# A change to a kernel

A Trainium2 kernel in Tile for eight cores. Each change is traced through the code before it is run; then its result is given, and at the end why.

## The inputs

From the reference program:

~~~python
D_MODEL = 1024
BATCH = 1
SEQ = 1024
DEPTH = 1
D_MIX = D_MODEL
D_ATTN = D_MIX // 2
D_POOL = D_MIX - D_ATTN
HEAD_DIM = 64
N_Q_HEADS = D_ATTN // HEAD_DIM
N_KV_HEADS = 2
Q_PER_KV = N_Q_HEADS // N_KV_HEADS
D_KV = N_KV_HEADS * HEAD_DIM
WINDOW = 128
BLOCK = 128
N_BUCKETS = 32
MAX_DISTANCE = 128
POOL_WINDOWS = (2, 4, 8, 16)
N_POOL_GROUPS = len(POOL_WINDOWS)
POOL_GROUP = D_POOL // N_POOL_GROUPS
D_IN = 2 * D_ATTN + 2 * D_KV + 2 * D_POOL
EPS = 1e-6
NEG = -1e30
CHUNK = 64
N_PREV_CHUNKS = 8
BAND_CHUNKS = N_PREV_CHUNKS + 1
N_HEADS = 16
D_ATTN_2 = N_HEADS * HEAD_DIM
D_CONV = D_MODEL
CONV_WIDTH = 3
MAX_REL = 256
D_FF = 4 * D_MODEL
N_BRANCHES = 2
NEG_INF = -1e30
_drawn_inputs = setup_float32
def setup_float32(seed=0):
    out = dict(first_inputs(seed))
    for name, value in second_inputs(seed + 1).items():
        if name != "x":
            out[name + "_2"] = value
    return out
def setup_float32(seed=0):
    import zlib
    import numpy as np
    out = dict(_drawn_inputs(seed))
    spreads = {}
    factors = {'attn_sink': 8.0,
     'q_norm_g_2': 8.0,
     'k_norm_g_2': 8.0,
     'rel_bias_2': 3.345,
     'conv_b_2': 7.381,
     'b_gate_2': 8.0}
    for name, (base, spread) in spreads.items():
        noise = np.random.default_rng([zlib.crc32(name.encode()), seed]).standard_normal(out[name].shape)
        drawn = base * np.exp(spread * noise) if base else spread * noise
        out[name] = __import__('jax').numpy.asarray(drawn.astype(out[name].dtype))
    for name, factor in factors.items():
        out[name] = (out[name] * factor).astype(out[name].dtype)
    return out
def setup_inputs():
    return {k: jnp.asarray(v).astype(jnp.bfloat16) for k, v in setup_float32(0).items()}
~~~

## The kernel

This version passes the check below.

~~~python
import math
import ml_dtypes
import numpy as np
import concourse.bass as bass
from concourse import mybir
from concourse.libnrt import PhysicalAddress, get_dma_mask_from_physical, logical_to_physical_core_id
BF = mybir.dt.bfloat16
F32 = mybir.dt.float32
ACT = mybir.ActivationFunctionType
ALU = mybir.AluOpType
AX = mybir.AxisListType
NEG = -1e30
EPS = 1e-6
CORES = ("core_a", "core_b", "hbm")
def input_shard_spec():
    return {
        "rel_bias_2": (CORES, None),
        "conv_w_2": (None, CORES),
        "conv_b_2": (CORES,),
        "w_up_2": (None, CORES),
        "w_down_2": (CORES, None),
    }
def _bucket(rel):
    n = np.abs(rel)
    nf = np.maximum(n, 1).astype(np.float64)
    large = 8 + np.floor(np.log(nf / 8) / math.log(16) * 8 + 1e-9).astype(np.int64)
    large = np.minimum(large, 15)
    return np.where(rel > 0, 16, 0) + np.where(n < 8, n, large)
def _onehot():
    t = np.zeros((33, 512), np.float32)
    for i in range(511):
        rel = i - 255
        if abs(rel) <= 128:
            t[int(_bucket(np.array(rel))), i] = 1.0
        else:
            t[32, i] = NEG
    return t.astype(ml_dtypes.bfloat16)
def _pool_mats():
    t = np.zeros((8, 144, 512), np.float32)
    for c in range(8):
        for g, w in enumerate((2, 4, 8, 16)):
            left = w // 2
            right = w - 1 - left
            for i in range(128):
                s = c * 128 + i
                lo, hi = max(s - left, 0), min(s + right + 1, 1024)
                for j in range(lo, hi):
                    t[c, j - c * 128 + 8, g * 128 + i] += 1.0 / (hi - lo)
                t[c, i + 8, g * 128 + i] -= 1.0
    return t.astype(ml_dtypes.bfloat16)
def _edge_mask():
    t = np.zeros((8, 128, 2), np.float32)
    t[0, :, 0] = -NEG
    t[7, :, 1] = -NEG
    return t
def _blob():
    return np.eye(128, dtype=np.float32).astype(ml_dtypes.bfloat16)
class _InOrder:
    def __init__(self, tc, eng, dep):
        self.tc, self.eng, self.dep, self.on, self.last = tc, eng, dep, False, None
    def __getattr__(self, name):
        fn = getattr(self.eng, name)
        def call(*args, **kw):
            i = fn(*args, **kw)
            if name not in ("dma_start", "partition_id") and hasattr(i, "ins"):
                if self.on and self.last is not None:
                    self.tc.add_manual_dep(i.ins, self.last, self.dep, reason="issue order")
                self.last = i.ins.name
            return i
        return call
def kernel(tc, ins, outs):
    nc = tc.nc
    issue_dep = mybir.DependencyInfo(mybir.DependencyClass.NoSync, mybir.DependencyReason.DATA)
    V, S, G, T = (_InOrder(tc, e, issue_dep) for e in (nc.vector, nc.scalar, nc.gpsimd, nc.tensor))
    SP = nc.sync
    def in_order(on):
        for e in (V, S, T):
            e.on = on
    groups = [list(range(8))]
    blob_d = nc.inline_tensor(_blob(), name="blob_c")
    oneh_d = nc.inline_tensor(_onehot(), name="oneh_c")
    emask_d = nc.inline_tensor(_edge_mask(), name="emask_c")
    cblob_d = nc.inline_tensor(_pool_mats(), name="cblob_c")
    sync_dep = mybir.DependencyInfo(mybir.DependencyClass.Sync, mybir.DependencyReason.DATA)
    def after(a, b):
        tc.add_manual_dep(a.ins, b.ins.name, sync_dep, reason="order")
    def behind(a, b):
        tc.add_manual_dep(a.ins, b.ins.name, issue_dep, reason="issue order")
        return a
    pid = SP.partition_id()
    gp = G.partition_id()
    x_in = ins["x"][0]
    w_in = ins["w_in"][0].rearrange("(k p) f -> p k f", p=128)
    w_in2 = ins["w_in_2"].rearrange("(k p) f -> p k f", p=128)
    w_gate = ins["w_gate_2"].rearrange("(k p) f -> p k f", p=128)
    from contextlib import ExitStack
    with ExitStack() as es:
        cst = es.enter_context(tc.sbuf_pool(name="cst", bufs=1))
        wp = es.enter_context(tc.sbuf_pool(name="wp", bufs=8))
        pool = {}
        def psum(name):
            if pool:
                pool["cm"].__exit__(None, None, None)
            pool["cm"] = tc.psum_pool(name=name, bufs=2, reuse_waits="tile")
            pool["ps"] = pool["cm"].__enter__()
            pool["mm"] = {"ps1": 3, "ps2": 4, "ps3": 8}[name]
        psum("ps1")
        b1cm = tc.sbuf_pool(name="b1", bufs=1)
        b1 = b1cm.__enter__()
        def mm(name="mm"):
            return pool["ps"].tile([128, 512], F32, name=name, tag="mm", bufs=pool["mm"])
        def big(name="S"):
            return pool["ps"].tile([128, 2, 512], F32, name=name, tag="S")
        def one(name="S1"):
            return pool["ps"].tile([128, 512], F32, name=name, tag="S1", bufs=4)
        uh = b1.tile([128, 512], BF, name="uh")
        V.memset(uh[:], 0.0)
        def warm(n):
            p = mm("warm")
            for _ in range(n):
                T.matmul(p[:], uh[:, 0:128], uh[:], start=True, stop=True)
        def trp(name="tr"):
            return pool["ps"].tile([128, 8, 128], BF, name=name, tag="mm", bufs=pool["mm"])
        def flat(ap):
            return ap.rearrange("p a b -> p (a b)")
        def skew(t, row, n):
            a = t[row:row + 1, :]
            return bass.AP(a.tensor, a.offset + 127, [list(a.ap[0]), [-1, 128], [1, n]])
        xb = [b1.tile([128, 1024], BF, name=f"x{j}") for j in (0, 2)]
        x_own = cst.tile([128, 1024], BF, name="x_own")
        xb.insert(1, x_own)
        blk = [(pid + 7) % 8, pid, (pid + 1) % 8]
        SP.dma_start(out=x_own[:], in_=x_in[bass.ds(pid * 128, 128), :])
        grow = b1.tile([65, 1024], BF, name="grow")
        S.dma_start(out=grow[0:1, :], in_=ins["pre_norm_g"][0:1, :])
        blob = cst.tile([128, 128], BF, name="blob")
        S.dma_start(out=blob[:], in_=blob_d[:])
        oneh = cst.tile([33, 512], BF, name="oneh")
        S.dma_start(out=oneh[:], in_=oneh_d[:])
        ident = blob[:, 0:128]
        relb = b1.tile([33, 8], BF, name="relb")
        V.memset(relb[32:33, :], 1.0)
        S.dma_start(out=relb[0:32, :], in_=ins["rel_bias"][:, :])
        G.dma_start(out=grow[32:33, :], in_=ins["post_norm_g"][0:1, :])
        G.dma_start(out=grow[64:65, :], in_=ins["norm1_g_2"].rearrange("(a f) -> a f", a=1))
        rows = b1.tile([28, 128], BF, name="rows")
        G.dma_start(out=rows[20:28, :], in_=ins["norm2_g_2"].rearrange("(k p) -> k p", p=128))
        sink = b1.tile([128, 8], BF, name="sink")
        G.dma_start(out=sink[:], in_=ins["attn_sink"][0:1, :].to_broadcast([128, 8]))
        em = b1.tile([128, 2], F32, name="em")
        G.dma_start(out=em[:], in_=emask_d[bass.ds(gp, 1), :, :].rearrange("a p c -> (a p) c"))
        for j in (0, 2):
            SP.dma_start(out=xb[j][:], in_=x_in[bass.ds(blk[j] * 128, 128), :])
        cblob = b1.tile([128, 512], BF, name="cblob")
        cblob2 = b1.tile([128, 512], BF, name="cblob2")
        V.memset(cblob2[:], 0.0)
        loads = []
        def load(out, in_, dep=None):
            d = SP.dma_start(out=out, in_=in_)
            if dep is not None:
                after(d, dep)
            elif len(loads) >= 3:
                after(d, loads[-3])
            loads.append(d)
            return d
        gTr, cTr, aTr = (cst.tile([128, 8, 128], BF, name=n) for n in ("gTr", "cTr", "aTr"))
        brow = grow[0:1, :]
        in0 = wp.tile([128, 8, 768], BF, name="in0", tag="w")
        for c in range(2):
            load(in0[:, c * 4:c * 4 + 4, 0:512], w_in[:, c * 4:c * 4 + 4, 0:512])
        load(in0[:, :, 512:768], w_in[:, :, 512:768])
        in1 = wp.tile([128, 8, 512], BF, name="in1", tag="w")
        load(in1[:, 0:4, :], w_in[:, 0:4, 1280:1792])
        in_order(True)
        ones = cst.tile([65, 128], BF, name="ones")
        V.memset(ones[:], 1.0)
        mhalf = cst.tile([128, 8], F32, name="mhalf")
        V.memset(mhalf[:], -0.5)
        actw = b1.tile([1, 1], F32, name="actw")
        S.activation(actw[:], mhalf[0:1, 0:1], ACT.Exp)
        pows = []
        def rstd_of(ss, n, d, name, pool):
            ms = pool.tile([128, n], F32, name=name + "ms")
            V.tensor_scalar(ms[:], ss, 1.0 / d, EPS, ALU.mult, ALU.add)
            r = pool.tile([128, n], F32, name=name + "r")
            pows.append(G.tensor_tensor(r[:], ms[:], mhalf[:, 0:n], ALU.pow))
            return r
        def bcast(i):
            ps_ = [one("pgb") for _ in range(2)]
            for n in range(2):
                T.matmul(ps_[n][:], ones[32 * i:32 * i + 1, :], grow[32 * i:32 * i + 1, n * 512:(n + 1) * 512], start=True, stop=True)
            return ps_
        def bcast_out(ps_, t, copy):
            for n in range(2):
                copy(t[:, n * 512:(n + 1) * 512], ps_[n][:])
            return t
        for _ in range(3):
            T.matmul(mm("warm")[:, 0:8], uh[:, 0:128], uh[:, 0:8], start=True, stop=True)
        for _ in range(3):
            T.matmul(one("warm")[:, 0:8], uh[:, 0:128], uh[:, 0:8], start=True, stop=True)
        gpre = bcast_out(bcast(0), b1.tile([128, 1024], BF, name="gpre"), lambda o, i: V.tensor_scalar(o, i, 32.0, None, ALU.mult))
        pe = mm("pe")
        T.matmul(pe[0:8, :], relb[:], oneh[:], start=True, stop=True)
        er1 = b1.tile([8, 512], BF, name="er1")
        warm(5)
        hT1 = b1.tile([128, 8, 384], BF, name="hT1")
        rr = {}
        ssb = b1.tile([128, 1], F32, name="ssb")
        for j in (1, 0, 2):
            ss = b1.tile([128, 1], F32, name=f"ss{j}")
            junk = b1.tile([128, 1024], BF, name=f"junk{j}", tag="junk")
            w = 512 if j == 1 else 1024
            S.activation(junk[:, 0:w], xb[j][:, 0:w], ACT.Square, accum_out=ss[:])
            if j == 1:
                V.tensor_tensor_reduce(out=junk[:, 512:1024], in0=x_own[:, 512:1024], in1=x_own[:, 512:1024], scale=1.0, scalar=1024 * EPS,
                                       op0=ALU.mult, op1=ALU.add, accum_out=ssb[:])
            rr[j] = ss
        hs = {}
        own_ss = b1.tile([128, 1], F32, name="own_ss")
        def r_of(j):
            if j == 1:
                ms = own_ss
                V.tensor_tensor(ms[:], rr[j][:], ssb[:], ALU.add)
            else:
                ms = b1.tile([128, 1], F32, name=f"n1{j}ms")
                V.tensor_scalar(ms[:], rr[j][:], 1024 * EPS, None, ALU.add)
            rr[j] = b1.tile([128, 1], F32, name=f"n1{j}r")
            pows.append(G.tensor_tensor(rr[j][:], ms[:], mhalf[:, 0:1], ALU.pow))
            hs[j] = b1.tile([128, 1024], BF, name=f"h{j}", tag="h", bufs=2)
        def h_of(j, n):
            h = hs[j]
            sl = slice(n * 512, n * 512 + 512)
            p = trp()
            V.scalar_tensor_tensor(out=h[:, sl], in0=xb[j][:, sl], scalar=rr[j][:, 0:1], in1=gpre[:, sl], op0=ALU.mult, op1=ALU.mult)
            for k in range(4):
                T.transpose(p[:, k, :], h[:, n * 512 + k * 128:n * 512 + (k + 1) * 128], ident)
            (V.tensor_copy if (j, n) == (2, 1) else S.copy)(hT1[:, n * 4:n * 4 + 4, j * 128:(j + 1) * 128], p[:, 0:4, :])
        qT1 = b1.tile([128, 4, 128], BF, name="qT1")
        def q_of(g, between=None):
            pq = one("pq")
            for t in range(2):
                if t == 1 and between:
                    between()
                for k in range(8):
                    T.matmul(pq[:, t * 128:(t + 1) * 128], in0[:, k, (2 * g + t) * 128:(2 * g + t + 1) * 128],
                             hT1[:, k, 128:256], start=(k == 0), stop=(k == 7))
            return pq
        def q_out(g, pq):
            pq4 = pq[:, 0:256].rearrange("p (a b) -> p a b", a=2)
            for e in range(2):
                V.tensor_scalar(qT1[64 * g:64 * g + 64, e::2, :], pq4[64 * e:64 * e + 64], -0.125, None, ALU.mult)
        r_of(1)
        V.tensor_scalar(er1[:], pe[0:8, :], -1.0, None, ALU.mult)
        T1 = b1.tile([128, 8, 384], BF, name="T1", tag="T1")
        bg_r = ins["b_gate_2"].rearrange("(a r p) -> a r p", a=2, r=8)
        rb2 = b1.tile([2, 513], BF, name="rb2")
        for c in range(2):
            for t in (2 * c, 2 * c + 1):
                for g in range(2):
                    if c == 0 or g == 0:
                        SP.dma_start(out=T1[:, t * 2 + g, :], in_=skew(er1, g * 4 + t, 384))
            if c == 0:
                load(in1[:, 4:8, :], w_in[:, 4:8, 1280:1792])
                SP.dma_start(out=rb2[:], in_=ins["rel_bias_2"][:, :])
        SP.dma_start(out=cblob[:], in_=cblob_d[bass.ds(pid, 1), 0:128, :].rearrange("a p c -> (a p) c"))
        SP.dma_start(out=cblob2[0:16, :], in_=cblob_d[bass.ds(pid, 1), 128:144, :].rearrange("a p c -> (a p) c"))
        in2 = wp.tile([128, 8, 1024], BF, name="in2", tag="w")
        for c in range(2):
            load(in2[:, c * 4:c * 4 + 4, 0:512], w_in[:, c * 4:c * 4 + 4, 768:1280])
        plw = b1.tile([128, 4, 128], BF, name="plw")
        SP.dma_start(out=plw[:], in_=ins["pool_w"][0].rearrange("g c d -> c g d"))
        for c in range(2):
            load(in2[:, c * 4:c * 4 + 4, 512:1024], w_in[:, c * 4:c * 4 + 4, 1792:2304])
        wout1 = wp.tile([128, 8, 1024], BF, name="wout1", tag="w")
        wo_r = ins["w_out"][0].rearrange("(k p) f -> p k f", p=128)
        for c in (0, 2, 4, 6):
            wout_load = load(wout1[:, c:c + 2, :], wo_r[:, c:c + 2, :])
        SP.dma_start(out=brow, in_=ins["b_gate_2"][1024:2048].rearrange("(a f) -> a f", a=1))
        w2 = wp.tile([128, 8, 7, 128], BF, name="w2", tag="w")
        seg = [0, 1024, 2048, 3072, 4096, 5120]
        for s in range(3):
            load(w2[:, :, s, :], w_in2[:, :, bass.ds(pid * 128 + seg[s], 128)])
        h_of(1, 0)
        r_of(0)
        h_of(1, 1)
        h_of(0, 0)
        pq0 = q_of(0)
        r_of(2)
        h_of(0, 1)
        def last_blocks():
            h_of(2, 0)
            h_of(2, 1)
        pq1 = q_of(1, last_blocks)
        for t in range(2, 4):
            behind(G.dma_start(out=T1[:, t * 2 + 1, :], in_=skew(er1, 4 + t, 384)), pows[-1])
        behind(G.dma_start(out=rows[0:8, :], in_=bg_r[1]), pows[-1])
        behind(G.dma_start(out=rows[8:12, :], in_=ins["pool_scale"][0].rearrange("(k p) -> k p", p=128)), pows[-1])
        behind(G.dma_start(out=rows[12:15, :], in_=ins["conv_w_2"][:, :]), pows[-1])
        behind(G.dma_start(out=rows[15:16, :], in_=ins["conv_b_2"].rearrange("(k p) -> k p", p=128)), pows[-1])
        behind(G.dma_start(out=rows[16:18, :], in_=bg_r[:, bass.ds(gp, 1), :].rearrange("a r p -> (a r) p")), pows[-1])
        for i, nm in ((18, "q_norm_g_2"), (19, "k_norm_g_2")):
            for hh in range(2):
                behind(G.dma_start(out=rows[i:i + 1, hh * 64:hh * 64 + 64], in_=ins[nm].rearrange("(k p) -> k p", k=1)), pows[-1])
        q_out(0, pq0)
        q_out(1, pq1)
        pk = mm("pk")
        for k in range(8):
            T.matmul(pk[:, 0:384], in0[:, k, 512:640], hT1[:, k, :], start=(k == 0), stop=(k == 7))
        kT1 = b1.tile([128, 384], BF, name="kT1")
        S.copy(kT1[:], pk[:, 0:384])
        pv = mm("pv")
        for j in range(3):
            for k in range(8):
                T.matmul(pv[:, j * 128:(j + 1) * 128], hT1[:, k, j * 128:(j + 1) * 128], in0[:, k, 640:768], start=(k == 0), stop=(k == 7))
        v1 = b1.tile([128, 3, 128], BF, name="v1")
        S.copy(flat(v1[:]), pv[:, 0:384])
        sinkf = b1.tile([128, 4, 2], F32, name="sinkf")
        def t1_edges(c):
            for e, o in ((0, 0), (1, 256)):
                V.tensor_scalar(T1[:, c * 4:c * 4 + 4, o:o + 128], T1[:, c * 4:c * 4 + 4, o:o + 128], em[:, e:e + 1], None, ALU.add)
        t1_edges(0)
        V.tensor_copy(sinkf[:], sink[:].rearrange("p (g t) -> p t g", g=2))
        nsink = b1.tile([128, 8], F32, name="nsink")
        V.tensor_scalar(nsink[:], flat(sinkf[:]), -1.0, None, ALU.mult)
        T2 = cst.tile([128, 2, 640], BF, name="T2")
        nm1 = b1.tile([128, 8], F32, name="nm1")
        l1 = b1.tile([128, 8], F32, name="l1")
        po1 = pool["ps"].tile([128, 512], F32, name="po1", tag="po1", bufs=1)
        b1s = {}
        def b1_scores(t):
            ss_ = [one() for _ in range(2)]
            for g in range(2):
                T.matmul(ss_[g][:, 0:384], qT1[64 * g:64 * g + 64, t, :], kT1[64 * g:64 * g + 64, :], start=True, stop=True)
            for g in range(2):
                c = t * 2 + g
                sg = ss_[g][:, 0:384]
                V.tensor_tensor_reduce(out=sg, in0=sg, in1=T1[:, c, :], scale=1.0,
                                       scalar=nsink[:, c:c + 1], op0=ALU.add, op1=ALU.min, accum_out=nm1[:, c:c + 1])
                pr = b1.tile([128, 384], BF, name="pr", tag="pr", bufs=4)
                S.activation(pr[:], sg, ACT.Exp, scale=-1.0, bias=nm1[:, c:c + 1], accum_out=l1[:, c:c + 1])
                b1s[c] = pr
        def b1_pt(t):
            pt = trp("pt")
            for g in range(2):
                for j in range(3):
                    T.transpose(pt[:, g * 3 + j, :], b1s[t * 2 + g][:, j * 128:(j + 1) * 128], ident)
            pts = b1.tile([128, 6, 128], BF, name="pts", tag="pts", bufs=2)
            (S.copy if t == 3 else V.tensor_copy)(pts[:], pt[:, 0:6, :])
            b1s["p", t] = pts
        def b1_pv(t):
            for g in range(2):
                h = g * 4 + t
                for j in range(3):
                    T.matmul(po1[:, h * 64:(h + 1) * 64], b1s["p", t][:, g * 3 + j, :], v1[:, j, g * 64:(g + 1) * 64], start=(j == 0), stop=(j == 2))
        uTs = b1.tile([128, 4, 144], BF, name="uTs")
        def pool_u(c):
            pu = mm("pu")
            for g in range(2):
                for k in range(8):
                    T.matmul(pu[:, g * 144:(g + 1) * 144], in1[:, k, (c * 2 + g) * 128:(c * 2 + g + 1) * 128], hT1[:, k, 120:264], start=(k == 0), stop=(k == 7))
            V.tensor_copy(flat(uTs[:, c * 2:c * 2 + 2, :]), pu[:, 0:288])
        u1 = b1.tile([128, 512], BF, name="u1")
        def pool_t():
            put = trp("put")
            for g in range(4):
                T.transpose(put[:, g, :], uTs[:, g, 0:128], ident)
            for g in range(4):
                T.transpose(put[0:16, 4 + g, :], uTs[:, g, 128:144], ident)
            V.tensor_copy(u1[:], flat(put[:, 0:4, :]))
            V.tensor_copy(uh[0:16, :], flat(put[0:16, 4:8, :]))
        yT1 = b1.tile([128, 4, 128], BF, name="yT1")
        def pool_y():
            py = mm("py")
            for g in range(4):
                T.matmul(py[:, g * 128:(g + 1) * 128], u1[:, g * 128:(g + 1) * 128], cblob[:, g * 128:(g + 1) * 128], start=True, stop=False)
                T.matmul(py[:, g * 128:(g + 1) * 128], uh[:, g * 128:(g + 1) * 128], cblob2[:, g * 128:(g + 1) * 128], start=False, stop=True)
            return py
        mixT = b1.tile([128, 8, 128], BF, name="mixT")
        b1_scores(0)
        b1_scores(1)
        pool_u(0)
        pool_u(1)
        b1_pt(0)
        t1_edges(1)
        b1_scores(2)
        pool_t()
        er2 = b1.tile([2, 768], BF, name="er2")
        V.tensor_scalar(er2[:, 0:384], rb2[:, 512:513].to_broadcast([2, 384]), -1.0, None, ALU.mult)
        V.tensor_scalar(er2[:, 384:768], rb2[:, 511:127:-1], -1.0, None, ALU.mult)
        b1_pv(0)
        pga = mm("pga")
        for k in range(8):
            T.matmul(pga[:], hT1[:, k, 128:256], in2[:, k, 0:512], start=(k == 0), stop=(k == 7))
        ptc = one("ptc")
        T.matmul(ptc[:, 0:28], rows[0:28, :], ident[0:28, 0:28], start=True, stop=True)
        cols = cst.tile([128, 28], F32, name="cols")
        V.tensor_copy(cols[:], ptc[:, 0:28])
        ps2 = b1.tile([128, 4], F32, name="ps2")
        V.tensor_scalar(ps2[:], cols[:, 8:12], 0.5, None, ALU.mult)
        b1_pt(1)
        sga = b1.tile([128, 512], F32, name="sga", tag="sg", bufs=2)
        S.activation(sga[:], pga[:], ACT.Tanh, scale=0.5)
        b1_scores(3)
        py = pool_y()
        b1_pv(1)
        es1 = b1.tile([128, 8], F32, name="es1")
        V.tensor_tensor(es1[:], flat(sinkf[:]), nm1[:], ALU.add)
        S.activation(es1[:], es1[:], ACT.Exp)
        V.scalar_tensor_tensor(out=sga[:], in0=sga[:], scalar=1.0, in1=pga[:], op0=ALU.add, op1=ALU.mult)
        b1_pt(2)
        pg1 = bcast(1)
        b1_pt(3)
        S.copy(flat(yT1[:]), py[:])
        V.tensor_tensor(l1[:], l1[:], es1[:], ALU.add)
        rl1 = b1.tile([128, 8], F32, name="rl1")
        V.reciprocal(rl1[:], l1[:])
        V.tensor_scalar(rl1[:], rl1[:], 0.5, None, ALU.mult)
        V.tensor_tensor(sga[:].rearrange("p (g t d) -> p g t d", g=2, t=4), sga[:].rearrange("p (g t d) -> p g t d", g=2, t=4),
                        rl1[:].rearrange("p (t g) -> p g t", g=2).unsqueeze(3).to_broadcast([128, 2, 4, 64]), ALU.mult)
        pgp = mm("pgp")
        def gate_p(t):
            for k in range(8):
                T.matmul(pgp[:, t * 128:(t + 1) * 128], in2[:, k, 512 + t * 128:512 + (t + 1) * 128], hT1[:, k, 128:256], start=(k == 0), stop=(k == 7))
        gate_p(0)
        b1_pv(2)
        gate_p(1)
        b1_pv(3)
        pg = bcast_out(pg1, b1.tile([128, 1024], BF, name="pg"), S.copy)
        a1 = b1.tile([128, 512], BF, name="a1")
        V.tensor_tensor(a1[:], po1[:], sga[:], ALU.mult)
        gate_p(2)
        pp = mm("pp")
        for g in range(4):
            T.matmul(pp[:, g * 128:(g + 1) * 128], plw[:, g, :], yT1[:, g, :], start=True, stop=True)
        pta = trp("pta")
        for t in range(4):
            T.transpose(pta[:, t, :], a1[:, t * 128:(t + 1) * 128], ident)
        V.tensor_copy(mixT[:, 0:4, :], pta[:, 0:4, :])
        gate_p(3)
        sgp = b1.tile([128, 512], F32, name="sgp", tag="sg", bufs=2)
        S.activation(sgp[:], pgp[:], ACT.Tanh, scale=0.5)
        V.scalar_tensor_tensor(out=sgp[:], in0=sgp[:], scalar=1.0, in1=pgp[:], op0=ALU.add, op1=ALU.mult)
        for g in range(4):
            V.scalar_tensor_tensor(out=mixT[:, 4 + g, :], in0=pp[:, g * 128:(g + 1) * 128], scalar=ps2[:, g:g + 1], in1=sgp[:, g * 128:(g + 1) * 128], op0=ALU.mult, op1=ALU.mult)
        pmx = [one("pmx") for _ in range(4)]
        def pm(c, k):
            T.matmul(pmx[c][:, 0:256], mixT[:, k, :], wout1[:, k, c * 256:(c + 1) * 256], start=(k == 0), stop=(k == 7))
        for k in range(4):
            for c in range(4):
                pm(c, k)
        ssm = b1.tile([128, 4], F32, name="ssm")
        junkm = b1.tile([128, 1024], BF, name="junkm", tag="junk")
        A1 = b1.tile([128, 1024], F32, name="A1", tag="T1")
        for c in range(4):
            for k in range(4, 8):
                pm(c, k)
        def m_sq(c):
            S.activation(junkm[:, c * 256:(c + 1) * 256], pmx[c][:, 0:256], ACT.Square, accum_out=ssm[:, c:c + 1])
        def m_g(c):
            sl = slice(c * 256, (c + 1) * 256)
            V.tensor_tensor(A1[:, sl], pmx[c][:, 0:256], pg[:, sl], ALU.mult)
        for c in range(4):
            m_sq(c)
            if c < 3:
                m_g(c)
        msm = b1.tile([128, 1], F32, name="msm")
        V.reduce_sum(msm[:], ssm[:], axis=AX.X)
        m_g(3)
        rm = rstd_of(msm[:], 1, 1024, "pn", b1)
        x1 = cst.tile([128, 1024], F32, name="x1")
        wgc = wp.tile([128, 8, 1024], BF, name="wgc", tag="w")
        for c in range(4):
            load(wgc[:, c * 2:c * 2 + 2, :], w_gate[:, c * 2:c * 2 + 2, 1024:2048])
        pgc = [one("pgc") for _ in range(2)]
        gn = cst.tile([128, 1024], BF, name="gn")
        for n in range(2):
            T.matmul(pgc[n][:], ones[0:1, :], brow[:, n * 512:(n + 1) * 512], start=True, stop=False)
        pg2 = bcast(2)
        warm(10)
        sxa = b1.tile([128, 1], F32, name="sxa")
        saa = b1.tile([128, 1], F32, name="saa")
        S.activation(junkm[:], A1[:], ACT.Square, accum_out=saa[:])
        junkx = b1.tile([128, 1024], BF, name="junkx", tag="h", bufs=2)
        V.tensor_tensor_reduce(out=junkx[:], in0=A1[:], in1=x_own[:], scale=2.0, scalar=0.0, op0=ALU.mult, op1=ALU.add, accum_out=sxa[:])
        w1 = b1.tile([128, 1], F32, name="w1")
        V.scalar_tensor_tensor(out=w1[:], in0=saa[:], scalar=rm[:, 0:1], in1=sxa[:], op0=ALU.mult, op1=ALU.add)
        V.scalar_tensor_tensor(out=w1[:], in0=w1[:], scalar=rm[:, 0:1], in1=own_ss[:], op0=ALU.mult, op1=ALU.add)
        V.tensor_scalar(w1[:], w1[:], 1.0 / 1024, EPS, ALU.mult, ALU.max)
        def x1_of(c):
            sl = slice(c * 256, (c + 1) * 256)
            V.scalar_tensor_tensor(out=x1[:, sl], in0=A1[:, sl], scalar=rm[:, 0:1], in1=x_own[:, sl], op0=ALU.mult, op1=ALU.add)
        for c in (2, 3):
            S.activation(x1[:, c * 256:(c + 1) * 256], A1[:, c * 256:(c + 1) * 256], ACT.Copy, scale=rm[:, 0:1])
        g1b = bcast_out(pg2, b1.tile([128, 1024], BF, name="g1b"), S.copy)
        def x1_add(c):
            sl = slice(c * 256, (c + 1) * 256)
            return G.tensor_tensor(x1[:, sl], x1[:, sl], x_own[:, sl], ALU.add)
        rx = b1.tile([128, 1], F32, name="rx")
        rx_i = G.tensor_tensor(rx[:], w1[:], mhalf[:, 0:1], ALU.pow)
        behind(x1_add(2), rx_i)
        h2 = b1.tile([128, 1024], BF, name="h2", tag="h", bufs=2)
        hTo = cst.tile([128, 4, 2, 128], BF, name="hTo")
        def gate_c(c, ks=range(2)):
            for k in ks:
                for n in range(2):
                    T.matmul(pgc[n][:], hTo[:, c, k, :], wgc[:, c * 2 + k, n * 512:(n + 1) * 512], start=False, stop=(c == 3 and k == 1))
        x1_of(0)
        x1_of(1)
        behind(x1_add(3), rx_i)
        for c in range(4):
            sl = slice(c * 256, (c + 1) * 256)
            if True:
                V.scalar_tensor_tensor(out=h2[:, sl], in0=x1[:, sl], scalar=rx[:, 0:1], in1=g1b[:, sl], op0=ALU.mult, op1=ALU.mult)
                pht = trp("pht")
                for k in range(2):
                    T.transpose(pht[:, k, :], h2[:, c * 256 + k * 128:c * 256 + (k + 1) * 128], ident)
                ho = S.copy(hTo[:, c], pht[:, 0:2, :])
            if c == 1:
                gate_c(0, (0,))
            elif c == 2:
                gate_c(0, (1,))
        for c in range(1, 4):
            gate_c(c)
        for n in range(2):
            S.activation(gn[:, n * 512:(n + 1) * 512], pgc[n][:], ACT.Tanh, scale=0.5)
        load(w2[:, :, 4, :], w_in2[:, :, bass.ds(pid * 128 + seg[4], 128)], dep=ho)
        for hh in range(2):
            after(SP.dma_start(out=T2[:, hh, :], in_=skew(er2, hh, 640)), ho)
        gqk = cst.tile([128, 1], F32, name="gqk")
        V.scalar_tensor_tensor(out=gqk[:], in0=cols[:, 18:19], scalar=-0.125, in1=cols[:, 19:20], op0=ALU.mult, op1=ALU.mult)
        bgh = cst.tile([128, 2], F32, name="bgh")
        V.tensor_scalar(bgh[:], cols[:, 16:18], 0.5, None, ALU.mult)
        dg = cst.tile([128, 3, 128], BF, name="dg")
        for j in range(3):
            V.tensor_scalar(dg[:, j, :], ident, cols[:, 12 + j:13 + j], None, ALU.mult)
        in_order(False)
        b1cm.__exit__(None, None, None)
        psum("ps2")
        ac = es.enter_context(tc.sbuf_pool(name="ac", bufs=1, reuse_waits="tile"))
        hTa = wp.tile([128, 4, 8, 2, 128], BF, name="hTa", tag="w")
        with tc.collective(replica_groups=groups, shared_outs=[hTa[:]], sems=4, stream="h") as cc:
            for n in range(4):
                inc = cc.remote_dma_broadcast_einops(hTa[:, n].rearrange("p r k f -> p r (k f)"), hTo[:, n].rearrange("p k f -> p (k f)"),
                                                     remote_sem=cc.sems[n], repeat="R p f -> S p R f")
                cc.wait_inc(cc.sems[n], inc, acquire=[hTa[:, n]])
        gTc = ac.tile([128, 8, 128], BF, name="gTc")
        qT = ac.tile([128, 8, 128], BF, name="qT")
        kT = ac.tile([128, 8, 128], BF, name="kT")
        vv = ac.tile([128, 8, 128], BF, name="vv")
        yT = ac.tile([128, 8, 128], BF, name="yT")
        kf = flat(kT[:])
        st = {}
        first = []
        def qkv_mm(b, n, ks=range(4)):
            if n == 0 and ks[0] == 0:
                st["p", b] = mm("pqkv")
            for k in ks:
                i = T.matmul(st["p", b][:, 0:384], hTa[:, n * 2 + k // 2, b, k % 2, :], w2[:, n * 4 + k, 0:3, :].rearrange("p s f -> p (s f)"),
                             start=(n == 0 and k == 0), stop=(n == 1 and k == 3))
                first.append(i)
        def qkv_out(b, first=False):
            p = st["p", b]
            raw = ac.tile([128, 256], F32, name="raw", tag="raw", bufs=3)
            S.copy(raw[:], p[:, 0:256])
            sq = ac.tile([128, 256], F32, name="sq", tag="sq", bufs=2)
            if first:
                S.activation(sq[:], raw[:], ACT.Square)
            else:
                G.tensor_tensor(sq[:], raw[:], raw[:], ALU.mult)
            S.copy(vv[:, b, :], p[:, 256:384])
            st["sq", b] = sq, ac.tile([128, 4], F32, name="sqs", tag="sqs", bufs=2)
            st["raw", b] = raw
        def qkv_rstd(b):
            sq, sqs = st["sq", b]
            V.reduce_sum(sqs[:], sq[:].rearrange("p (g d) -> p g d", d=64), axis=AX.X)
            ms = ac.tile([128, 4], F32, name="qms", tag="qms", bufs=2)
            V.tensor_scalar(ms[:], sqs[:], 1.0 / 64, EPS, ALU.mult, ALU.add)
            rq = ac.tile([128, 4], F32, name="rq", tag="rq", bufs=2)
            G.tensor_tensor(rq[:], ms[:], mhalf[:, 0:4], ALU.pow)
            st["rq", b] = rq
        def qkv_scale(b):
            raw = st["raw", b]
            rq = st["rq", b]
            qk = ac.tile([128, 256], BF, name="qk", tag="qk", bufs=3)
            V.tensor_tensor(qk[:].rearrange("p (g d) -> p g d", d=64), raw[:].rearrange("p (g d) -> p g d", d=64),
                            rq[:].unsqueeze(2).to_broadcast([128, 4, 64]), ALU.mult)
            st["qk", b] = qk
        def qk_tr(b, ob=None):
            p = trp("pqk")
            if b is not None:
                T.transpose(p[:, 1, :], st["qk", b][:, 128:256], ident)
                T.transpose(p[:, 0, :], st["qk", b][:, 0:128], ident)
            if ob is not None:
                T.transpose(p[:, 2, :], st["on", ob][:], ident)
            if b is not None:
                V.tensor_scalar(kT[:, b, :], p[:, 1, :], gqk[:, 0:1], None, ALU.mult)
                S.copy(qT[:, b, :], p[:, 0, :])
            if ob is not None:
                S.copy(yT[:, ob, :], p[:, 2, :])
        def dims(b):
            nt = min(b, 4) + 1
            return nt, nt * 128, b - nt + 1
        def scores(b, h):
            nt, n, k0 = dims(b)
            half = n // 2
            off = 640 - n
            if h == 0:
                st["l", b] = ac.tile([128, 2], F32, name="l2", tag="l2", bufs=3)
            s_ = big()
            for c in range(2):
                T.matmul(s_[:, c, 0:half], qT[64 * h:64 * h + 64, b, :], kf[64 * h:64 * h + 64, k0 * 128 + c * half:k0 * 128 + (c + 1) * half],
                         start=True, stop=True)
            m = ac.tile([128, 1], F32, name="m2", tag="m2", bufs=4)
            V.tensor_tensor_reduce(out=s_[:, :, 0:half], in0=s_[:, :, 0:half],
                                   in1=T2[:, h, off:640].rearrange("p (c f) -> p c f", c=2), scale=1.0,
                                   scalar=3e38, op0=ALU.add, op1=ALU.min, accum_out=m[:])
            st["s", b, h] = s_, m
        def soft(b, h):
            nt, n, k0 = dims(b)
            half = n // 2
            s_, m = st["s", b, h]
            pr = ac.tile([128, 640], BF, name="pr2", tag="pr2", bufs=4)
            S.activation(pr[:, 0:n].rearrange("p (c f) -> p c f", c=2), s_[:, :, 0:half], ACT.Exp, scale=-1.0, bias=m[:, 0:1], accum_out=st["l", b][:, h:h + 1])
            st["pr", b, h] = pr
        def pv_tr(b, hs=range(2)):
            nt, n, k0 = dims(b)
            for h in hs:
                pt = trp("pt2")
                for j in range(nt):
                    T.transpose(pt[:, j, :], st["pr", b, h][:, j * 128:(j + 1) * 128], ident)
                st["pt", b, h] = pt
        def pv_ev(b, h, copy=None):
            nt, n, k0 = dims(b)
            pts = ac.tile([128, 5, 128], BF, name="pts2", tag="pts2", bufs=3)
            (copy or (V.tensor_copy if h == 0 else S.copy))(pts[:, 0:nt, :], st["pt", b, h][:, 0:nt, :])
            st["pts", b, h] = pts
        def pv_mm(b):
            nt, n, k0 = dims(b)
            po = mm("po")
            for h in range(2):
                for j in range(nt):
                    T.matmul(po[:, 64 * h:64 * h + 64], st["pts", b, h][:, j, :], vv[:, k0 + j, 64 * h:64 * h + 64], start=(j == 0), stop=(j == nt - 1))
            def evac():
                rl = ac.tile([128, 2], F32, name="rl2", tag="rl2", bufs=2)
                V.reciprocal(rl[:], st["l", b][:])
                on = ac.tile([128, 128], BF, name="on", tag="on", bufs=2)
                V.tensor_tensor(on[:].rearrange("p (h d) -> p h d", h=2), po[:, 0:128].rearrange("p (h d) -> p h d", h=2),
                                rl[:].unsqueeze(2).to_broadcast([128, 2, 64]), ALU.mult)
                st["on", b] = on
            return evac
        def gemm_t(s, hf, between=None):
            p = mm("pg")
            for k in range(8):
                if k == 4 and between:
                    between()
                T.matmul(p[:].rearrange("p (r f) -> p r f", r=4), w2[:, k, s, :], hTa[:, k // 2, hf * 4:hf * 4 + 4, k % 2, :], start=(k == 0), stop=(k == 7))
            return p
        gt = ac.tile([128, 1024], BF, name="gt")
        uu = ac.tile([128, 1026], BF, name="uu")
        V.memset(uu[:, 0:2], 0.0)
        ycT = ac.tile([128, 1024], BF, name="ycT")
        def a2a(dst, src, stream):
            with tc.collective(replica_groups=groups, shared_outs=[dst], sems=1, stream=stream) as cc:
                inc = cc.remote_dma_broadcast_einops(dst, src, remote_sem=cc.sems[0], rearrange="R p S f -> S p R f")
                st["sent"] = cc.last_trigger.ins
                cc.wait_inc(cc.sems[0], inc, acquire=[dst])
        def gates(hf, between=None):
            p = gemm_t(6, hf, between)
            S.activation(gt[:, hf * 512:(hf + 1) * 512], p[:], ACT.Tanh, scale=0.5, bias=bgh[:, 0:1])
            if hf == 1:
                a2a(gTr[:], gt[:].rearrange("p (s f) -> p s f", s=8), "g")
            return None
        def conv_c(hf):
            p = gemm_t(4, hf)
            st["c", hf] = ac.tile([128, 512], F32, name="cgs", tag="cgs", bufs=2)
            S.copy(st["c", hf][:], p[:])
            return None
        def conv_x(hf):
            p = gemm_t(5, hf)
            def evac():
                V.tensor_tensor(uu[:, 2 + hf * 512:2 + (hf + 1) * 512], p[:], st["c", hf][:], ALU.mult)
            return evac
        def conv_b(hf):
            pc = mm("pc")
            for j in range(3):
                T.matmul(pc[:], dg[:, j, :], uu[:, hf * 512 + j:hf * 512 + j + 512], start=(j == 0), stop=(j == 2))
            p = gemm_t(3, hf)
            bgs = ac.tile([128, 512], F32, name="bgs", tag="cgs", bufs=2)
            S.copy(bgs[:], p[:])
            def evac():
                V.scalar_tensor_tensor(out=ycT[:, hf * 512:(hf + 1) * 512], in0=pc[:], scalar=cols[:, 15:16], in1=bgs[:], op0=ALU.add, op1=ALU.mult)
                if hf == 1:
                    a2a(cTr[:], ycT[:].rearrange("p (s f) -> p s f", s=8), "c")
            return evac
        mg = ac.tile([128, 8, 128], BF, name="mg")
        mc = ac.tile([128, 8, 128], F32, name="mc", tag="f4", bufs=2)
        ma = ac.tile([128, 8, 128], F32, name="ma", tag="f4", bufs=2)
        def conv_proj(n, ts=range(4)):
            if ts[0] == 0:
                st["pc2", n] = mm("pc2")
            pc2 = st["pc2", n]
            sl = slice(n * 4, n * 4 + 4)
            for t in ts:
                for k in range(8):
                    T.matmul(pc2[:, t * 128:(t + 1) * 128], wcp[:, k, (n * 4 + t) * 128:(n * 4 + t + 1) * 128], cTr[:, k, :], start=(k == 0), stop=(k == 7))
            def evac():
                if ts[-1] == 3:
                    V.scalar_tensor_tensor(out=flat(mc[:, sl, :]), in0=flat(gTc[:, sl, :]), scalar=1.0, in1=pc2[:], op0=ALU.add, op1=ALU.mult)
            return evac
        filler = [(conv_c, 1), (conv_x, 1), (conv_b, 0), (conv_b, 1), (gates, 0), None, None]
        for ks in ((0, 1), (2, 3)):
            for b in range(3):
                qkv_mm(b, 0, ks)
        load(w2[:, :, 5, :], w_in2[:, :, bass.ds(pid * 128 + seg[5], 128)], dep=first[0])
        load(w2[:, :, 3, :], w_in2[:, :, bass.ds(pid * 128 + seg[3], 128)], dep=first[0])
        load(w2[:, :, 6, :], w_gate[:, :, bass.ds(pid * 128, 128)])
        def load_w(name, src):
            t = wp.tile([128, 8, 1024], BF, name=name, tag="w")
            for c in range(4):
                load(t[:, c * 2:(c + 1) * 2, :], src[:, c * 2:(c + 1) * 2, :])
            return t
        wcp = load_w("wcp", ins["w_conv_proj_2"].rearrange("(k p) f -> p k f", p=128))
        wap = load_w("wap", ins["w_attn_proj_2"].rearrange("(k p) f -> p k f", p=128))
        wo2 = load_w("wo2", ins["w_out_2"].rearrange("(k p) f -> p k f", p=128))
        wud = wp.tile([128, 2, 4096], BF, name="wud", tag="w")
        wup = wud[:, 0, :].rearrange("p (k f) -> p k f", k=8)
        wdn = wud[:, 1, :].rearrange("p (k f) -> p k f", k=4)
        wup_r = ins["w_up_2"].rearrange("(k p) f -> p k f", p=128)
        for c in range(2):
            load(wup[:, c * 4:c * 4 + 4, :], wup_r[:, c * 4:c * 4 + 4, :])
        wdn_r = ins["w_down_2"].rearrange("(k p) f -> p k f", p=128)
        for c in range(2):
            load(wdn[:, c * 2:c * 2 + 2, :], wdn_r[:, c * 2:c * 2 + 2, :])
        in_order(True)
        p = trp("pgt")
        for t in range(8):
            T.transpose(p[:, t, :], gn[:, t * 128:(t + 1) * 128], ident)
        S.copy(gTc[:], p[:])
        for b in range(3):
            qkv_mm(b, 1)
            qkv_out(b, True)
            qkv_rstd(b)
        qkv_scale(0)
        conv_c(0)
        qk_tr(0)
        pend = [conv_x(0)]
        V.memset(T2[0:64, :, 576:640], -NEG)
        V.memset(T2[64:128, :, 0:64], -NEG)
        qkv_scale(1)
        qkv_scale(2)
        def flush():
            for f in pend:
                if f is not None:
                    f()
            pend.clear()
        for i in range(7):
            nxt = i + 2 if 3 <= i + 2 < 8 else None
            scores(i, 0)
            if i == 6:
                qkv_scale(7)
            soft(i, 0)
            flush()
            scores(i, 1)
            if nxt:
                qkv_mm(nxt, 0)
                qkv_mm(nxt, 1)
                qkv_out(nxt)
            soft(i, 1)
            if i >= 1:
                pv_tr(i - 1)
                if i < 6:
                    pv_ev(i - 1, 0)
                    pv_ev(i - 1, 1, V.tensor_copy if i >= 5 else None)
            if i < 6:
                qk_tr(i + 1, i - 2 if i >= 2 else None)
            else:
                def between():
                    qk_tr(7, 4)
                    pv_ev(5, 0)
                    pv_ev(5, 1, V.tensor_copy)
                gates(1, between)
            if nxt:
                qkv_rstd(nxt)
            if filler[i]:
                pend.append(filler[i][0](filler[i][1]))
            if i >= 1:
                pv_mm(i - 1)()
            if nxt and i < 5:
                qkv_scale(nxt)
        scores(7, 0)
        flush()
        scores(7, 1)
        qk_tr(None, 5)
        soft(7, 0)
        soft(7, 1)
        pv_tr(6)
        pv_ev(6, 0)
        pv_ev(6, 1, V.tensor_copy)
        conv_proj(0, (0, 1))
        pv_tr(7, (0,))
        pv_ev(7, 0)
        conv_proj(0, (2,))
        pv_tr(7, (1,))
        on6 = pv_mm(6)
        pv_ev(7, 1, V.tensor_copy)
        on6()
        merge0 = conv_proj(0, (3,))
        on7 = pv_mm(7)
        qk_tr(None, 6)
        on7()
        conv_proj(1, (0,))
        qk_tr(None, 7)
        merge0()
        conv_proj(1, (1, 2, 3))()
        in_order(False)
        a2a(aTr[:], yT[:], "a")
        psum("ps3")
        px2 = [mm("px2") for _ in range(4)]
        in_order(True)
        def px(c, k):
            T.matmul(px2[c][:, 0:256], mg[:, k, :], wo2[:, k, c * 256:(c + 1) * 256], start=(k == 0), stop=(k == 7))
        for q in range(4):
            pa2 = mm("pa2")
            for t in range(2):
                for k in range(8):
                    T.matmul(pa2[:, t * 128:(t + 1) * 128], wap[:, k, (q * 2 + t) * 128:(q * 2 + t + 1) * 128], aTr[:, k, :], start=(k == 0), stop=(k == 7))
            sl = slice(q * 2, q * 2 + 2)
            V.scalar_tensor_tensor(out=flat(ma[:, sl, :]), in0=flat(gTr[:, sl, :]), scalar=1.0, in1=pa2[:, 0:256], op0=ALU.add, op1=ALU.mult)
            V.tensor_tensor(mg[:, sl, :], ma[:, sl, :], mc[:, sl, :], ALU.add)
        x2 = ac.tile([128, 1024], F32, name="x2", tag="f4", bufs=2)
        x2b = ac.tile([128, 1024], BF, name="x2b")
        ss2 = ac.tile([128, 2], F32, name="ss2")
        hTo2 = ac.tile([128, 4, 2, 128], BF, name="hTo2")
        hTa2 = wp.tile([128, 4, 8, 2, 128], BF, name="hTa2", tag="w")
        with tc.collective(replica_groups=groups, shared_outs=[hTa2[:]], sems=4, stream="h2") as cc:
            def x2_of(c, out):
                sl = slice(c * 256, (c + 1) * 256)
                V.scalar_tensor_tensor(out=out[:, sl], in0=px2[c][:, 0:256], scalar=0.5, in1=x1[:, sl], op0=ALU.mult, op1=ALU.add)
            def send(c):
                p = trp("pxt")
                for t in range(2):
                    T.transpose(p[:, t, :], x2b[:, c * 256 + t * 128:c * 256 + (t + 1) * 128], ident)
                for t in range(2):
                    S.activation(hTo2[:, c, t], p[:, t, :], ACT.Copy, scale=cols[:, 20 + c * 2 + t:21 + c * 2 + t])
                inc = cc.remote_dma_broadcast_einops(hTa2[:, c].rearrange("p r k f -> p r (k f)"), hTo2[:, c].rearrange("p k f -> p (k f)"),
                                                     remote_sem=cc.sems[c], repeat="R p f -> S p R f")
                cc.wait_inc(cc.sems[c], inc, acquire=[hTa2[:, c]])
            def pxs(c, k0, k1):
                for k in range(k0, k1):
                    px(c, k)
            pxs(0, 0, 6)
            pxs(1, 0, 2)
            pxs(0, 6, 8)
            x2_of(0, x2b)
            pxs(1, 2, 8)
            x2_of(1, x2b)
            send(0)
            pxs(2, 0, 4)
            send(1)
            pxs(2, 4, 8)
            x2_of(2, x2b)
            pxs(3, 0, 4)
            send(2)
            pxs(3, 4, 8)
            x2_of(3, x2b)
            send(3)
            for c in range(4):
                x2_of(c, x2)
        in_order(False)
        junk2 = ac.tile([128, 1024], BF, name="junk2")
        for n in range(2):
            sl = slice(n * 512, (n + 1) * 512)
            S.activation(junk2[:, sl], x2[:, sl], ACT.Square, accum_out=ss2[:, n:n + 1])
        ss2s = ac.tile([128, 1], F32, name="ss2s")
        V.tensor_tensor(ss2s[:], ss2[:, 0:1], ss2[:, 1:2], ALU.add)
        ms2 = ac.tile([128, 1], F32, name="ms2")
        V.tensor_scalar(ms2[:], ss2s[:], 1.0 / 1024, EPS, ALU.mult, ALU.add)
        r2 = ac.tile([128, 1], F32, name="r2")
        V.reciprocal(r2[:], ms2[:])
        uT = wp.tile([128, 4, 1024], BF, name="uT", tag="w")
        parts = wp.tile([128, 8192], BF, name="parts", tag="w")
        def up(z, t, hf, c):
            for k in range(2):
                T.matmul(z.rearrange("p (r f) -> p r f", r=4), wup[:, c * 2 + k, t * 128:(t + 1) * 128], hTa2[:, c, hf * 4:hf * 4 + 4, k, :],
                         start=(c == 0 and k == 0), stop=(c == 3 and k == 1))
        def relu2(z, t, hf):
            rz = ac.tile([128, 512], F32, name="rz", tag="cgs", bufs=2)
            S.activation(rz[:], z, ACT.Relu)
            V.scalar_tensor_tensor(out=uT[:, t, hf * 512:(hf + 1) * 512], in0=z, scalar=0.0, in1=rz[:], op0=ALU.max, op1=ALU.mult)
        T.on = True
        zs = [mm("z")[:] for _ in range(4)]
        for c in range(4):
            for t in range(4):
                up(zs[t], t, 0, c)
                if c == 3:
                    relu2(zs[t], t, 0)
        for t in range(4):
            z = mm("z")[:]
            for c in range(4):
                up(z, t, 1, c)
            relu2(z, t, 1)
        T.on = False
        rcv = wp.tile([128, 8192], BF, name="rcv", tag="w")
        oa = wp.tile([128, 8192], BF, name="oa", tag="w")
        ob = ac.tile([128, 1024], BF, name="ob")
        out = outs[0][0].rearrange("(r p) f -> p r f", p=128)
        pieces = [(0, 256), (256, 256), (512, 256), (768, 192), (960, 64)]
        def queued():
            return tc.issue_after(st["sent"])
        def down(c0, w):
            part = parts[:, c0 * 8:(c0 + w) * 8].rearrange("p (s f) -> p s f", s=8)
            n = 512 // w
            for s2 in range(8 // n):
                p = mm("pd")
                for s in range(n):
                    for k in range(4):
                        T.matmul(p[:, s * w:(s + 1) * w], uT[:, k, (s2 * n + s) * 128:(s2 * n + s + 1) * 128], wdn[:, k, c0:c0 + w],
                                 start=(k == 0), stop=(k == 3))
                S.copy(flat(part[:, s2 * n:(s2 + 1) * n, :]), p[:, 0:n * w])
            with queued():
                a2a(rcv[:, c0 * 8:(c0 + w) * 8].rearrange("p (s f) -> p s f", s=8), part, f"d{c0}")
        def fin(c0, w, subs, last=False):
            for f, ws, pe in subs:
                rv = rcv[:, f * 8:(f + ws) * 8].rearrange("p (s f) -> p s f", s=8)
                fs = slice(f, f + ws)
                if pe:
                    p = mm("pf2")
                    for k in range(8):
                        T.matmul(p[:, 0:ws], ident, rv[:, k, :], start=(k == 0), stop=(k == 7))
                    red = p[:, 0:ws]
                else:
                    sm = ac.tile([128, 256], F32, name="sm", tag="sm", bufs=2)
                    V.reduce_sum(sm[:, 0:ws], rv.rearrange("p s f -> p f s"), axis=AX.X)
                    red = sm[:, 0:ws]
                V.scalar_tensor_tensor(out=ob[:, fs], in0=red, scalar=r2[:, 0:1], in1=x2[:, fs], op0=ALU.mult, op1=ALU.add)
            cs = slice(c0, c0 + w)
            o = oa[:, c0 * 8:(c0 + w) * 8].rearrange("p (s f) -> p s f", s=8)
            with queued(), tc.collective(replica_groups=groups, shared_outs=[o], sems=2, stream=f"o{c0}") as cc:
                for arm in tc.SwitchCoreId([mybir.EngineType.Pool], n=128):
                    rank = arm.logical % 8
                    root = logical_to_physical_core_id(arm.logical - rank, arm.node_id_4)
                    to = PhysicalAddress.from_phys(root, node_id=arm.node_id_4)
                    mask = get_dma_mask_from_physical(arm.pa.phys, root)
                    n_eng = bin(mask).count("1")
                    def sent(c, src):
                        c.wait_inc(c.sems[1], n_eng, acquire_for_writing=[src], block_collective=True)
                    if rank == 0:
                        inc = 0
                        for r in range(1, 8):
                            src = logical_to_physical_core_id(arm.logical + r, arm.node_id_4)
                            inc += bin(get_dma_mask_from_physical(src, root)).count("1")
                        cc.wait_entry_barrier(synchronizes=[o])
                        cc.wait_inc(cc.sems[0], inc, acquire=[o])
                        continue
                    cc.remote_dma(o[:, rank, :], ob[:, cs], remote_sem=cc.sems[0], pid=to.pnc, routing_id=to.rid, dma_engine_mask=mask,
                                  local_sem=cc.sems[1])
                    if "open" in st:
                        sent(*st["open"])
                    if last:
                        sent(cc, ob[:, cs])
                st["open"] = cc, ob[:, cs]
            st["sent"] = nc.cur_bb.bb.instructions[-1]
            with tc.If(pid == 0):
                SP.dma_start(out=out[:, 0, cs], in_=ob[:, cs])
                SP.dma_start(out=out[:, 1:8, cs], in_=o[:, 1:8, :])
        down(*pieces[0])
        down(*pieces[1])
        fin(0, 256, [(0, 256, False)])
        down(*pieces[2])
        fin(256, 256, [(256, 256, False)])
        down(*pieces[3])
        down(*pieces[4])
        fin(512, 256, [(512, 256, False)])
        fin(768, 256, [(768, 192, True), (960, 64, True)], last=True)
        pool["cm"].__exit__(None, None, None)
~~~

## The check

Each version is built for the chip and then run in the instruction-level simulator with its race detector on. The run must end, and the outputs must be finite and agree with the reference within bounds. A version can fail by a data race, a semaphore race, a deadlock, NaN or inf, wrong values, a read of memory that it has not written, or a refusal by the build. The simulator fills memory that was never written with NaN and refuses most reads of bytes that still belong to an earlier tile. Tile gives a tile its slot at its first write; tiles of one tag take their slots in the order in which the code first writes them, while other ready work may be reordered; a deadlock over slots is found when the kernel is built.

## Change 1, to the kernel above

~~~diff
--- before.py
+++ after.py
@@ -904,12 +904,12 @@
         oa = wp.tile([128, 8192], BF, name="oa", tag="w")
         ob = ac.tile([128, 1024], BF, name="ob")
         out = outs[0][0].rearrange("(r p) f -> p r f", p=128)
-        pieces = [(0, 256), (256, 256), (512, 256), (768, 192), (960, 64)]
+        pieces = [(0, 256), (256, 256), (512, 256), (768, 128), (896, 64), (960, 64)]
         def queued():
             return tc.issue_after(st["sent"])
-        def down(c0, w):
+        def down(c0, w, n=None):
             part = parts[:, c0 * 8:(c0 + w) * 8].rearrange("p (s f) -> p s f", s=8)
-            n = 512 // w
+            n = n or 512 // w
             for s2 in range(8 // n):
                 p = mm("pd")
                 for s in range(n):
@@ -970,6 +970,7 @@
         fin(256, 256, [(256, 256, False)])
         down(*pieces[3])
         down(*pieces[4])
+        down(*pieces[5], 4)
         fin(512, 256, [(512, 256, False)])
-        fin(768, 256, [(768, 192, True), (960, 64, True)], last=True)
+        fin(768, 256, [(768, 128, True), (896, 64, True), (960, 64, True)], last=True)
         pool["cm"].__exit__(None, None, None)
~~~

### Trace

1. The hunks in order.
   - `pieces`: the tail (768,192),(960,64) becomes (768,128),(896,64),(960,64). This moves byte ranges of `parts` and `rcv` and the stream names `d768`, `d896`, `d960`.
   - `down(c0, w, n=None)` with `n = n or 512 // w`: sets how many destination slots share one PSUM tile `pd` (tag "mm", 8 buffers in ps3).
   - An added call `down(*pieces[5], 4)`: one more collective.
   - `fin(768, ...)`: three PE sub-reductions instead of two, each with a `pf2` tile of tag "mm".

2. Do the pieces cover the columns? 0–256, 256–512, 512–768, 768–896, 896–960, 960–1024: widths 256·3+128+64+64 = 1024. `parts[:, c0*8:(c0+w)*8]` gives 6144–7168, 7168–7680, 7680–8192 for the tail. They are disjoint and end exactly at 8192.

3. Loop counts in `down`.
   - w=128: n=4, `8 // 4` = 2 trips, columns s*128 up to 512 fp32, 2048 bytes, one bank.
   - w=64 (896): n=8, one trip, 8·64 = 512 columns.
   - w=64 with n=4: two trips, 256 columns each.
   - The old w=192 had n=2, four trips, 384 columns.
   All eight destinations are written each time: with n=4, trip 0 copies `part[:, 0:4, :]`, trip 1 copies `part[:, 4:8, :]`; with n=8 the one trip copies `part[:, 0:8, :]`. The copy reads `p[:, 0:n * w]`, 0:256 in the last call, exactly the columns the matmuls wrote.

4. Operand shapes. `flat(part[:, s2*n:(s2+1)*n, :])` merges two adjacent dims with s stride w and f stride 1, so it is contiguous; output n*w matches the input. `uT[:, k, (s2*n+s)*128 : ...]` reaches (4+3+1)*128 = 1024 at most. `wdn[:, k, 960:1024]` stays inside 1024. The 64-wide matmul is what the old last piece already had in shape.

5. Do accumulation groups sharing a bank clear one another? Each s runs k=0..3 with start and stop before the next s begins. The Trainium skill's PSUM page says a first matmul clears only the bits of the bank, not data, so a finished group's sums remain. Groups are sequential, so none is open when another starts.

6. PSUM slots. Tail allocations before: 4+1 `pd`, then two `pf2`; now 2+1+2 `pd`, then three `pf2`. Each `pd` is freed by its `S.copy`, each `pf2` by the `V.scalar_tensor_tensor` that writes `ob`. No `pf2` needs a later one before it can be freed, and the tag has 8 slots for the three of them.

7. Does the added collective break the order of triggers? `with queued(): a2a(...)` reads `st["sent"]` at call time; `a2a` then stores `cc.last_trigger.ins`. The chain is d768 → d896 → d960 → the `o512` instructions, because `fin(512...)` uses `queued()` with the latest value. The edge binds only instructions on that one engine and points backwards in program order, so no cycle arises. The stream name `d896` is unique among d0, d256, d512, d768, d960 and o0, o256, o512, o768.

8. Could the open output send in `st["open"]` be upset? When the three tail downs run, `st["open"]` holds the o256 collective; its local wait is made inside fin(512)'s arm. Previously two downs lay between; now three. Those collectives need all cores' receipts, and every core issues the same three before fin(512). The remote DMA of o256 was already issued, so its local semaphore rises without help from the downs. Semaphores: one more collective, on one more stream; of the 256 on the core some are reserved, and the allocator's reserve across streams is not printed. The increase is one collective and one stream.

9. `rcv` reads in `fin(768)`. (768,128): `rcv[:, 6144:7168]` as (s=8, f=128), the layout d768 delivered. (896,64): 7168:7680, d896. (960,64): 7680:8192, d960. Each sub matches one piece's boundaries and width, so the view is right; a sub spanning two pieces would have mixed layouts, and none does. `n` inside `down` does not change the layout, only PSUM grouping. Each `acquire=[dst]` covers the bytes read.

10. Output side. The `pf2` matmul writes p[:, 0:128] or 0:64, K=8 steps, start to stop. `ob[:, 768:1024]` is filled by 768–896, 896–960, 960–1024, before `cc.remote_dma(... ob[:, cs])` with cs 768–1024. `x2[:, fs]` and `r2` are unchanged. `oa` slices are unchanged.

11. Remote DMA geometry: `part` as p s f with f=128 is 256 bytes per destination per partition; f=64 is 128 bytes, as the old last piece. Old widths 256, 192 and 64 were accepted; 128 lies between and divides more evenly.

12. Weighing. The riskiest new access is the two-trip fill of `parts` for the last piece, closed by `for s2 in range(8 // n)` with n=4 covering slots 0–7 before `a2a` sends `part`. The residual risk is the extra stream's semaphore and trigger budget, which is small. The forecast is a pass.

Verdict before the run: it passes the check (chance of passing: 91 in 100).

### Result

The version passed the check.

## Why change 1 passed

A near version read memory that it had not written, or went out of bounds:

~~~text
concourse.bass_interp.WorkerFailure: Worker process crashed during simulation: 2 (exit code 1), 3 (exit code 1), 5 (exit code 1), 6 (exit code 1), 7 (exit code 1)
Worker 2 raised RuntimeError: Attempt to read data for sbuf tensor parts_1757 (id: 255) accessed memory that's potentially conflicting with
- w2_225 (line 279, id: 46)
(The other workers' errors are in this exception's `raised`, and on stderr.)
~~~

From that version to this one:

~~~diff
--- before.py
+++ after.py
@@ -905,10 +905,10 @@
         ob = ac.tile([128, 1024], BF, name="ob")
         out = outs[0][0].rearrange("(r p) f -> p r f", p=128)
-        pieces = [(0, 256), (256, 256), (512, 256), (768, 160), (928, 96)]
+        pieces = [(0, 256), (256, 256), (512, 256), (768, 128), (896, 64), (960, 64)]
         def queued():
             return tc.issue_after(st["sent"])
-        def down(c0, w):
+        def down(c0, w, n=None):
             part = parts[:, c0 * 8:(c0 + w) * 8].rearrange("p (s f) -> p s f", s=8)
-            n = 512 // w
+            n = n or 512 // w
             for s2 in range(8 // n):
                 p = mm("pd")
@@ -971,5 +971,6 @@
         down(*pieces[3])
         down(*pieces[4])
+        down(*pieces[5], 4)
         fin(512, 256, [(512, 256, False)])
-        fin(768, 256, [(768, 160, True), (928, 96, True)], last=True)
+        fin(768, 256, [(768, 128, True), (896, 64, True), (960, 64, True)], last=True)
         pool["cm"].__exit__(None, None, None)
~~~

The place most likely to break is the trip count in `for s2 in range(8 // n)` inside `down`. Floor division drops any remainder, so all eight destination slots of `part` are filled only if n divides 8.

Here `n = n or 512 // w` gives 4 for width 128, 8 for the 64 at 896 and 4 by argument for the 64 at 960. The trips are 2, 1 and 2, each covering slots 0–7, before `a2a` reads all of `part`. The three ranges of `parts` tile 6144–8192, and each `fin` sub matches one piece's range and layout in `rcv`.

The near version had widths 160 and 96. There n is 3 with two trips, writing slots 0–5, and 5 with one trip, writing slots 0–4. Slots 6–7 of the first and 5–7 of the second were never written, yet sent. `parts` takes a slot of tag "w" in `wp`, and the message names `w2` as the earlier tile: a read of `parts` "potentially conflicting with" `w2`. The message does not say which of the two pieces was read, but the sizes do: `w2` has 8·7·128 = 7168 elements per partition, so from the same slot start it overlaps the first piece's unwritten elements 7104–7424 and not the second's 7904–8192.

The rule comes from the code's floor division, and from the check's refusal to read bytes of an earlier tile.

On a chip. No chip run of this version is shown, and a pass in the simulator leaves that open.

The trace in hindsight. The forecast was right. Step 3 decided it: it ran n and the trips for each width and showed all eight destinations written; step 12 named that fill as the riskiest access. Step 8 rests on an unprinted semaphore allocator, and the pass settles that one more collective fits and that three `down` calls before `fin(512, ...)` do not hang in the simulator. Steps 2 and 9 recount correctly: 6144, 7168, 7680, 8192. The trace did not try a width whose n fails to divide 8, the case the near version shows.

To carry over. When a piece width sets a group size by floor division, as in `512 // w` and `8 // n`, recompute both for every new width and check that trips times group equals the slot count that is later read.
